# Reordering of the first half's q/k/v preparation, halo projection and value projection around the attention steps

A Trainium2 kernel in Tile, reviewed for correctness before it was run.

## The reference

~~~python
import jax, jax.numpy as jnp
from jax import lax
import numpy as np
D_MODEL = 1024
BATCH = 1
SEQ = 1024
DEPTH = 1
CHUNK = 128
GM_GROUPS = 8
GM_WIDTH = 512
GM_GROUP_DIM = GM_WIDTH // GM_GROUPS
N_HEADS = 8
N_KV_HEADS = 2
HEAD_DIM = 64
Q_PER_KV = N_HEADS // N_KV_HEADS
Q_WIDTH = N_HEADS * HEAD_DIM
KV_WIDTH = N_KV_HEADS * HEAD_DIM
WINDOW = 128
BLOCK = 128
N_BRANCH = 2
D_FF = ((-(-8 * D_MODEL // 3) + 255) // 256) * 256
IN_WIDTH = 2 * GM_WIDTH + Q_WIDTH + 2 * KV_WIDTH + N_BRANCH * D_MODEL
N_MOD = 6
EPS = 1e-6
NEG_INF = -1e30
kernel_name = "hybrid_gmlp_swa_alibi_adaln_encoder"
def rmsnorm(x, gain):
    xf = x.astype(jnp.float32)
    y = xf * lax.rsqrt(jnp.mean(xf * xf, axis=-1, keepdims=True) + EPS)
    return (y * gain.astype(jnp.float32)).astype(x.dtype)
def alibi_slopes():
    h = jnp.arange(1, N_HEADS + 1, dtype=jnp.float32)
    return jnp.exp2(-8.0 * h / N_HEADS)
def gmlp_branch(u, v, v_gain, w_s, b_s):
    b, s, _ = u.shape
    u = jax.nn.gelu(u)
    v = rmsnorm(jax.nn.gelu(v), v_gain)
    v = v.reshape(b, s // CHUNK, CHUNK, GM_GROUPS, GM_GROUP_DIM)
    mixed = jnp.einsum('gts,bnsgc->bntgc', w_s, v) + b_s.T[None, None, :, :, None]
    return u * mixed.reshape(b, s, GM_WIDTH)
def window_attention_branch(q, k, v, q_gain, k_gain, sink):
    b, s, _ = q.shape
    nb = s // BLOCK
    q = rmsnorm(q.reshape(b, s, N_HEADS, HEAD_DIM), q_gain)
    k = rmsnorm(k.reshape(b, s, N_KV_HEADS, HEAD_DIM), k_gain)
    v = v.reshape(b, s, N_KV_HEADS, HEAD_DIM)
    qb = q.reshape(b, nb, BLOCK, N_KV_HEADS, Q_PER_KV, HEAD_DIM)
    def band(t):
        tp = jnp.pad(t, ((0, 0), (BLOCK, BLOCK), (0, 0), (0, 0)))
        tp = tp.reshape(b, nb + 2, BLOCK, N_KV_HEADS, HEAD_DIM)
        return jnp.concatenate([tp[:, :-2], tp[:, 1:-1], tp[:, 2:]], axis=2)
    kb, vb = band(k), band(v)
    logits = jnp.einsum('bnqkgd,bnskd->bnkgqs', qb, kb).astype(jnp.float32) * (HEAD_DIM ** -0.5)
    qi = jnp.arange(BLOCK)[:, None]
    kj = jnp.arange(3 * BLOCK)[None, :]
    dist = jnp.abs(kj - BLOCK - qi)
    kpos = jnp.arange(nb)[:, None] * BLOCK - BLOCK + jnp.arange(3 * BLOCK)[None, :]
    valid = (dist <= WINDOW)[None] & ((kpos >= 0) & (kpos < s))[:, None, :]
    slopes = alibi_slopes().reshape(N_KV_HEADS, Q_PER_KV)
    bias = -slopes[:, :, None, None] * dist.astype(jnp.float32)[None, None]
    logits = jnp.where(valid[None, :, None, None], logits + bias[None, None], NEG_INF)
    sink_logit = jnp.broadcast_to(
        sink.astype(jnp.float32).reshape(1, 1, N_KV_HEADS, Q_PER_KV, 1, 1),
        logits.shape[:-1] + (1,))
    probs = jax.nn.softmax(jnp.concatenate([logits, sink_logit], axis=-1), axis=-1)[..., :-1]
    out = jnp.einsum('bnkgqs,bnskd->bnqkgd', probs.astype(vb.dtype), vb)
    return out.reshape(b, s, Q_WIDTH)
def hybrid_layer(x, c, w_ada, b_ada, norm1_g, w_in, gm_v_g, gm_w_s, gm_b_s,
                 q_norm_g, k_norm_g, attn_sink, w_a, w_b, w_o, norm2_g,
                 w_ffn_in, w_ffn_out):
    mod = jax.nn.silu(c) @ w_ada + b_ada
    sh1, sc1, gt1, sh2, sc2, gt2 = jnp.split(mod[:, None, :], N_MOD, axis=-1)
    h = rmsnorm(x, norm1_g) * (1.0 + sc1) + sh1
    z = h @ w_in
    cuts = np.cumsum([GM_WIDTH, GM_WIDTH, Q_WIDTH, KV_WIDTH, KV_WIDTH, D_MODEL]).tolist()
    u, v, q, k, va, gate_a, gate_b = jnp.split(z, cuts, axis=-1)
    a_out = gmlp_branch(u, v, gm_v_g, gm_w_s, gm_b_s) @ w_a
    b_out = window_attention_branch(q, k, va, q_norm_g, k_norm_g, attn_sink) @ w_b
    merged = jax.nn.sigmoid(gate_a) * a_out + jax.nn.sigmoid(gate_b) * b_out
    x = x + gt1 * (merged @ w_o)
    h2 = rmsnorm(x, norm2_g) * (1.0 + sc2) + sh2
    f_gate, f_up = jnp.split(h2 @ w_ffn_in, 2, axis=-1)
    x = x + gt2 * ((jax.nn.silu(f_gate) * f_up) @ w_ffn_out)
    return x
def setup_inputs(seed: int = 0) -> dict:
    key = jax.random.key(seed)
    ks = jax.random.split(key, 20)
    f32 = jnp.float32
    def nrm(k, shape, scale):
        return jax.random.normal(k, shape, f32) * scale
    def gain(k, shape):
        return 1.0 + 0.02 * jax.random.normal(k, shape, f32)
    L, D = DEPTH, D_MODEL
    return {
        "x": nrm(ks[0], (BATCH, SEQ, D), 1.0),
        "c": nrm(ks[1], (BATCH, D), 1.0),
        "w_ada": nrm(ks[2], (L, D, N_MOD * D), 0.5 * D ** -0.5),
        "b_ada": nrm(ks[3], (L, N_MOD * D), 0.02),
        "norm1_g": gain(ks[4], (L, D)),
        "w_in": nrm(ks[5], (L, D, IN_WIDTH), D ** -0.5),
        "gm_v_g": gain(ks[6], (L, GM_WIDTH)),
        "gm_w_s": nrm(ks[7], (L, GM_GROUPS, CHUNK, CHUNK), CHUNK ** -0.5),
        "gm_b_s": gain(ks[8], (L, GM_GROUPS, CHUNK)),
        "q_norm_g": gain(ks[9], (L, HEAD_DIM)),
        "k_norm_g": gain(ks[10], (L, HEAD_DIM)),
        "attn_sink": nrm(ks[11], (L, N_HEADS), 0.5),
        "w_a": nrm(ks[12], (L, GM_WIDTH, D), GM_WIDTH ** -0.5),
        "w_b": nrm(ks[13], (L, Q_WIDTH, D), Q_WIDTH ** -0.5),
        "w_o": nrm(ks[14], (L, D, D), D ** -0.5),
        "norm2_g": gain(ks[15], (L, D)),
        "w_ffn_in": nrm(ks[16], (L, D, 2 * D_FF), D ** -0.5),
        "w_ffn_out": nrm(ks[17], (L, D_FF, D), D_FF ** -0.5),
    }
def reference(x, c, w_ada, b_ada, norm1_g, w_in, gm_v_g, gm_w_s, gm_b_s,
              q_norm_g, k_norm_g, attn_sink, w_a, w_b, w_o, norm2_g,
              w_ffn_in, w_ffn_out):
    for l in range(DEPTH):
        x = hybrid_layer(x, c, w_ada[l], b_ada[l], norm1_g[l], w_in[l], gm_v_g[l],
                         gm_w_s[l], gm_b_s[l], q_norm_g[l], k_norm_g[l], attn_sink[l],
                         w_a[l], w_b[l], w_o[l], norm2_g[l], w_ffn_in[l], w_ffn_out[l])
    return x
_drawn_inputs = setup_inputs
def setup_inputs(seed=0):
    import zlib
    import numpy as np
    out = dict(_drawn_inputs(seed))
    spreads = {}
    factors = {'b_ada': 2.792,
     'norm1_g': 8.0,
     'gm_v_g': 8.0,
     'gm_b_s': 8.0,
     'q_norm_g': 8.0,
     'k_norm_g': 8.0,
     'attn_sink': 8.0,
     'norm2_g': 8.0}
    for name, (base, spread) in spreads.items():
        noise = np.random.default_rng([zlib.crc32(name.encode()), seed]).standard_normal(out[name].shape)
        drawn = base * np.exp(spread * noise) if base else spread * noise
        out[name] = __import__('jax').numpy.asarray(drawn.astype(out[name].dtype))
    for name, factor in factors.items():
        out[name] = (out[name] * factor).astype(out[name].dtype)
    return out
~~~

## The kernel before

This version passed the check below.

Parts that the change does not touch are left out, as marked.

~~~python
from contextlib import ExitStack
import concourse.bass as bass
import concourse.tile as tile
from concourse import mybir
from concourse.masks import make_identity
from concourse._compat import with_exitstack
F32 = mybir.dt.float32
F32R = mybir.dt.float32r
BF16 = mybir.dt.bfloat16
AF = mybir.ActivationFunctionType
ALU = mybir.AluOpType
AX = mybir.AxisListType
PSUM = bass.MemoryType.PSUM
P = 128
D = 1024
S = 1024
KT = D // P
HALF = 512
NT = HALF // P
NB = S // P
GW = 512
GROUPS = 8
HD = 64
NH = 8
NKV = 2
QPK = NH // NKV
DFF = 2816
NF = DFF // P
EPS = 1e-6
NEG = -1e30
UNIT = 1024
FA, FB, FC = 2, 1, 4
# ... lines 33 to 56 left out
):
# ... lines 58 to 70 left out
    V, A, G, T = (Engine(e) for e in (nc.vector, nc.scalar, nc.gpsimd, nc.tensor))
    pool = lambda name, bufs=1, **kw: tc.tile_pool(name=name, bufs=bufs, **kw)
# ... lines 73 to 78 left out
    dram = ctx.enter_context(tc.tile_pool(name="dram", bufs=1, space=bass.MemoryType.DRAM))
# ... lines 80 to 86 left out
    def mm_bank():
        return psum.tile([P, 512], F32, tag="mm", name=nm("mm"))
    def at_bank():
        return psum.tile([P, 512], F32, tag="at", name=nm("at"))
    def tmp(dt=F32):
        return t2.tile([P, 512], dt, tag="t2", name=nm("t2"))
    def stream(tag):
        return t2.tile([P, 512], F32, tag=tag, name=nm(tag), bufs=2)
    def midt(dt, shape):
        return mid.tile([P, 2048], dt, tag="mid", name=nm("mid")).rearrange(
            "p (a b) -> p a b", a=shape
        )
    def hid():
        return hpool.tile([P, 2048], F32R, tag="h", name=nm("h")).rearrange(
# ... lines 101 to 103 left out
    def jt(dt, shape):
        return jpools[0].tile([P, 2048], dt, tag="j", name=nm("j")).rearrange(
            "p (a b) -> p a b", a=shape
        )
    def sm(n, name):
        return small.tile([P, n], F32, tag=name, name=nm(name))
    def load(dst, src):
        tc.keep_in_program_order(nc.sync.dma_start(dst, src))
    def store(dst, src):
        return nc.gpsimd.dma_start(dst, src)
    def after(ins, prev):
        if prev is not None:
            tc.add_manual_dep(
# ... lines 117 to 120 left out
    def raw_unit(src):
        r = wpool.tile([P, UNIT], F32, tag="raw", name=nm("raw"))
# ... lines 123 to 125 left out
    def unit(src, eng=None, raw=None, behind=(None, None)):
        r = raw if raw is not None else raw_unit(src)
        h = wpool.tile([P, UNIT], F32R, tag="wh", name=nm("wh"))
        l = wpool.tile([P, UNIT], F32R, tag="wl", name=nm("wl"))
# ... lines 130 to 137 left out
    ident = const.tile([P, P], F32, tag="ident", name="ident")
    make_identity(nc, ident)
    identr = const.tile([P, P], F32R, tag="identr", name="identr")
    V.tensor_copy(identr, ident)
    ones = const.tile([P, P], F32, tag="ones", name="ones")
    V.memset(ones, 1.0)
    zeros = const.tile([P, P], F32R, tag="zeros", name="zeros")
    V.tensor_scalar(zeros, ones, 0.0, None, op0=ALU.mult)
    nhalf = const.tile([P, 16], F32, tag="nhalf", name="nhalf")
    V.memset(nhalf, -0.5)
    epsc = const.tile([P, 1], F32, tag="epsc", name="epsc")
    V.memset(epsc, EPS)
    cc = const.tile([P, 72], F32, tag="cc", name="cc")
    bada, g1c, g2c, bsT = cc[:, :48], cc[:, 48:56], cc[:, 56:64], cc[:, 64:72]
    badap = const.tile([P, 48], F32, tag="badap", name="badap")
    def load_cond():
        crow = wpool.tile([P, UNIT], F32, tag="raw", name="crow")[:80, :P]
        load(crow, c)
        return crow
    silu_t = const.tile([P, 32], F32, tag="silu_t", name="silu_t")[:, :KT]
    mod = const.tile([P, 48], F32, tag="mod", name="mod")
    acc_mod = const.tile([P, 48], F32, tag="acc_mod", name="acc_mod")
# ... lines 160 to 186 left out
    x1d = dram.tile([D, S], F32, tag="x1d", name="x1d")
    NP = NF // 2
    wS = dram.tile([NP, P, 4 * HALF], F32, tag="wS", name="wS")
    tA = dram.tile([NP, P, 4 * HALF], F32, tag="tA", name="tA")
    tB = dram.tile([NP, P, 4 * HALF], F32, tag="tB", name="tB")
    rows_d = lambda n, name, w=HALF: dram.tile([n, P, w], F32, tag=name, name=name)
    x0d, x1sd, pd = rows_d(KT, "x0d"), rows_d(KT, "x1sd"), rows_d(KT, "pd", 2048)
    silu_d = dram.tile([P, D], F32, tag="silu_d", name="silu_d")
# ... lines 195 to 198 left out
    silu_c = cpool.tile([P, D], F32, tag="c", name="silu_c")
    rows = apool.tile([P, GW + 2 * HD + NH], F32, tag="rows", name="rows")
    vgain, gq, gk = rows[:, :GW], rows[:, GW : GW + HD], rows[:, GW + HD : GW + 2 * HD]
    sinkb = rows[:, GW + 2 * HD :]
    gqk = apool.tile([P, HD], F32, tag="gqk", name="gqk")
    nsink = apool.tile([P, NH], F32, tag="nsink", name="nsink")
    bias = apool.tile([P, NH, 384], BF16, tag="bias", name="bias")
# ... lines 206 to 223 left out
    kbuf = apool.tile([P, 2, NKV, 5 * P], F32R, tag="kbuf", name="kbuf")
    def open_bank(bank, one, zero):
        T.matmul(bank, zero, one.unsqueeze(1).to_broadcast([P, 4, P]), start=True, stop=False)
    def rstd(sums, n, r):
# ... lines 228 to 241 left out
    def ss_tile():
        return small.tile([P, 640], F32, tag="ss", name=nm("ss"), bufs=1)
    rcol = [const.tile([P, 5], F32, tag=f"rcol{i}", name=f"rcol{i}") for i in range(4)]
# ... lines 245 to 277 left out
    def v_tile(ps):
        vt = attp.tile([P, 2, P], F32R, tag="vt", name=nm("vt"), bufs=5)
# ... lines 280 to 290 left out
    def k_transpose(i, kds):
# ... lines 292 to 300 left out
        V.tensor_tensor(kbuf[:, 1, :, cols], src, kbuf[:, 0, :, cols].bitcast(F32), op=ALU.subtract)
    def q_norm(q):
        qq = tmp()
        A.activation(qq, q, AF.Square)
# ... lines 305 to 313 left out
    def q_split(q):
        q3 = q.rearrange("p (h d) -> p h d", d=HD)
        out = []
        for g in range(2):
            qg = q3[:, g * 4 : g * 4 + 4, :]
            qhl = attp.tile([P, 512], F32R, tag="pt", name=nm("qhl"), bufs=6)
# ... lines 320 to 322 left out
        return out
    def q_transpose(qhls, qdst, bank=at_bank):
        for g, qhl in enumerate(qhls):
            pt = bank()
# ... lines 327 to 335 left out
    def scores(b, koff, kv, qs):
# ... lines 337 to 341 left out
        for j in range(QPK):
# ... lines 343 to 346 left out
            lb = attp.tile([P, 384], F32, tag="lb", name=nm("lb"), bufs=8)[:, :n]
# ... lines 348 to 366 left out
    def transposed(lbs):
        pts = []
        for c in range(0, lbs[0].shape[-1], P):
# ... lines 370 to 372 left out
            pH = attp.tile([P, 512], F32R, tag="pt", name=nm("pH"), bufs=6)
            pL = attp.tile([P, 512], F32R, tag="pt", name=nm("pL"), bufs=6)
# ... lines 375 to 392 left out
    EARLY = 6
    Q = HALF
# ... lines 395 to 474 left out
    nshb = const.tile([P, 16], F32, tag="nsh", name="nsh")
# ... lines 476 to 487 left out
    def block_part(name, k, src, kind, bias=None):
# ... lines 489 to 495 left out
        return lambda: V.scalar_tensor_tensor(out=l, in0=src, scalar=bias, in1=h.bitcast(F32),
                                              op0=ALU.add, op1=ALU.subtract)
    def block_sums(k, part, kinds, cast=None, last_low=None):
        a0, a1, b0, b1 = (chunk[x] for x in ("a0", "a1", "b0", "b1"))
        col = lambda t, i: t[:, i : i + 1]
# ... lines 501 to 545 left out
    def gate_load(d, q=None):
# ... lines 547 to 549 left out
        raws[d] = tuple(wpool.tile([P, UNIT], F32, tag="raw", name=nm("raw")) for _ in range(2))
# ... lines 551 to 560 left out
    def begin_split(src, n=UNIT):
        h, l = (wpool.tile([P, UNIT], F32R, tag=x, name=nm(x)) for x in ("wh", "wl"))
# ... lines 563 to 578 left out
    GSTEP = ((0, 0, "B11", 0), (1, 0, "T3", 1), (0, 1, "B21", 0), (2, 0, "T2", 2),
# ... lines 580 to 619 left out
    def half(hf):
        base = hf * NT
        koff = 0 if hf == 0 else NT - 1
        if hf == 0:
# ... lines 624 to 636 left out
            wq0, wu0 = (wpool.tile([P, UNIT], F32, tag="raw", name=nm("raw")) for _ in range(2))
# ... lines 638 to 685 left out
            pair = lambda: [wpool.tile([P, UNIT], F32R, tag=x, name=nm(x)) for x in ("wh", "wl")]
            wq, wu = pair(), pair()
            first_half, second_half = slice(0, 512), slice(512, UNIT)
            def high(w, raw, part):
                A.copy(w[0][:, part], raw[:, part])
            def lower(w, raw, part):
                V.tensor_tensor(w[1][:, part], raw[:, part], w[0][:, part].bitcast(F32),
                                op=ALU.subtract)
            def scaled(k, rb, part=slice(0, HALF)):
                V.scalar_tensor_tensor(out=xt[k][:, part], in0=xt[k][:, part],
                                       scalar=mod[:, SC1 + k : SC1 + k + 1],
# ... lines 697 to 719 left out
        def halo_rows():
# ... lines 721 to 723 left out
            A.activation(sq, raw, AF.Square, accum_out=ms[:, 0:1])
            return rstd(ms[:, 0:1], 1, rcol[0][:, NT:])
        halo_banks, row_low = {}, {}
        halo_banks = {}
        def halo_turned(g):
            pt = halo_banks[g] = at_bank()
            for i in range(4):
                T.transpose(pt[:, i * P : (i + 1) * P], xhb[:, 0, (4 * g + i) * P : (4 * g + i + 1) * P],
                            ident)
        def halo_columns(g):
# ... lines 734 to 741 left out
            V.tensor_tensor(lo, full, hi.bitcast(F32), op=ALU.subtract)
        def kv_tile(t):
            bank = kv_banks[t] = at_bank()
            for k in range(KT):
                w = kvs[k // 4]
                o = slice(k % 4 * 256, k % 4 * 256 + 256)
                hi, lo = chunks(k)[t] if t < NT else (hl4[:, k, :], hl4[:, KT + k, :])
                mm3(bank[:, :256], (hi, lo), (w[0][:, o], w[1][:, o]), k == 0, k == KT - 1)
        kv_banks, kvs = {}, []
        def project_first(ubk):
            r_next = r
            wq_, wu_ = wq, wu
            wq_raw, wu_raw = wq0, wu0
            root_row = None
            for k in range(KT):
                x, (j, odd) = xt[k], divmod(k, 2)
                h, l = (t[k // 4][:, k % 4, :] for t in (hH, hL))
                sh = mod[:, SH1 + k : SH1 + k + 1]
# ... lines 760 to 772 left out
                if odd and k < KT - 1:
                    wu_next = raw_unit(w_u[j + 1])
                elif not odd and k < KT - 2:
                    wq_next = raw_unit(w_q[j + 1])
                elif k >= KT - 2:
                    kv_raws.append(raw_unit(w_kv[k - KT + 2]))
                if k == 3:
# ... lines 780 to 783 left out
                if not k:
                    low()
                elif not odd:
                    lower(wu_, wu_raw, first_half)
                if k < KT - 1:
# ... lines 789 to 798 left out
                    if k < KT - 1:
                        wq_after = pair()
                        A.copy(wq_after[0], wq_next)
                        lower(wq_after, wq_next, first_half)
                if k == 4:
                    root_row = halo_rows()
                if k == 5:
                    load(rows, rowv.partition_broadcast(P))
                    A.activation(xhb[:, 0, :], xhb[:, 0, :], AF.Identity, scale=rcol[0][:, NT:])
                if k > 5:
                    for i in range(4) if k == 6 else range(4, KT):
                        root_row = after(store(x0d[i], xt[i]), root_row)
                if k == KT - 2:
                    kvs.append(unit(None, V, kv_raws[0]))
                if k == KT - 1:
                    w = midt(F32R, 2)
                    kvs.append([w[:, e, :] for e in range(2)])
                    high(kvs[1], kv_raws[1], slice(0, UNIT))
                    lower(kvs[1], kv_raws[1], slice(0, UNIT))
                    build_bias(*base_bias, (6, 7))
                o = slice(odd * 512, odd * 512 + 512)
                sts = chunks(k)
                def product(banks, w, a, b):
                    for t in range(NT):
                        first = banks is ubk and k + a + b == 0
                        T.matmul(banks[t], sts[t][a], w[b][:, o], start=first,
                                 stop=k == KT - 1 and (a, b) == ((0, 1) if banks is ubk else (1, 0)))
                q_group = [(qps, wq_, 0, 0), (qps, wq_, 0, 1), (qps, wq_, 1, 0)]
                u_group = [(ubk, wu_, 0, 0), (ubk, wu_, 1, 0), (ubk, wu_, 0, 1)]
                if k == 0:
                    group = q_group[:2] + u_group[:1] + q_group[2:] + u_group[1:]
                elif k < KT - 1:
                    group = q_group + u_group
                else:
                    group = u_group + q_group
                for n, args in enumerate(group):
                    product(*args)
                    if k == KT - 1 and n == 2:
                        for t in range(NT):
                            A.copy(ut[:, t, :], ubk[t])
                if odd and k < KT - 1:
                    wq_, wq_raw, wu_raw = wq_after, wq_next, wu_next
        kv_raws = []
        if hf == 0:
            ut = midt(F32, NT)
            project_first([at_bank() for _ in range(NT)])
        else:
            qps = [mm_bank() for _ in range(NT)]
            kbk = [at_bank() for _ in range(3)]
            kps = [kbk[t][:, :256] for t in range(nkv)]
            for k in range(KT):
                if k == 0:
                    wq, wk = early.pop(0), early.pop(0)
                if k == 4:
                    wk = unit(None, V, wk_raw)
# ... lines 854 to 860 left out
                oq, ok = (k % 2) * 512, (k % 4) * 256
                q_parts = [(qps[t], sts[t], wq, oq, 512) for t in range(NT)]
                k_parts = [(kps[t], st, wk, ok, 256) for t, st in enumerate(sts[1:])]
                for group in ((q_parts, k_parts) if k == 4 else (q_parts + k_parts,)):
                    for e in range(2):
# ... lines 866 to 871 left out
                if k in (2, 3):
                    ada_half_load(("hs", "xs")[k % 2])
                elif k > 3:
                    ada_half(("hs", "xs")[k % 2] if k < 6 else None, row_low.get(k - 4))
                if k % 2 == 1 and k < KT - 1:
# ... lines 877 to 880 left out
            attention_constants()
        else:
            G.tensor_copy(kbuf[:, :, :, 0 : 2 * P], kbuf[:, :, :, 3 * P : 5 * P].bitcast(F32))
            vts[0], vts[1] = halo_v[3], halo_v[4]
        qs = [midt(F32R, 16), midt(F32R, 16)]
        q_of = lambda t: qs[t // 2][:, (t % 2) * 8 : (t % 2) * 8 + 8, :]
        wvs = [] if hf == 0 else [unit(w_v[0], V)]
        in_order[0] = True
        qraw = midt(F32, 4)
        for t in range(NT):
            (V.tensor_copy if t % 2 else A.copy)(qraw[:, t, :], qps[t])
        def v_product(k):
            wv = wvs[k // 2]
            o = (k % 2) * 512
            for t in range(NT):
                cols = slice(t * P, (t + 1) * P)
                mm3(vps[t], (hH[k // 4][:, k % 4, cols], hL[k // 4][:, k % 4, cols]),
                     (wv[0][:, o : o + 512], wv[1][:, o : o + 512]), k == 0, k == KT - 1)
        srcs = [w_u[k] for k in range(4)] if hf else [w_v[k] for k in range(1, 4)]
        ng = len(srcs)
        srcs += [w_gb[0], w_ga[0], w_gb[1], w_ga[1], w_s]
        srcs += [w_ab[0], w_ab[1]]
        units = []
        ups = []
        gates0 = []
        due = [0]
        def prepare(eng=G):
            if srcs:
                units.append(unit(srcs.pop(0), eng))
                low_of[0] = unit_low[0]
        def begin_unit():
            r = raw_unit(srcs.pop(0))
            h, l = (wpool.tile([P, UNIT], F32R, tag=x, name=nm(x)) for x in ("wh", "wl"))
            A.copy(h, r)
            units.append((h, l))
            return lambda: V.tensor_tensor(l, r, h.bitcast(F32), op=ALU.subtract)
        def prepare_due():
            for _ in range(due[0]):
                prepare()
            due[0] = 0
        def gate_part(wg, pg, ks):
# ... lines 922 to 925 left out
        def gate(wg):
            pg = mm_bank()
            gate_part(wg, pg, range(KT))
            return pg
        def u_filler(k, ts):
            wu = units[k // 2]
            if not ups:
                ups.extend(mm_bank() for _ in range(NT))
            o = (k % 2) * 512
            for t in ts:
                cols = slice(t * P, (t + 1) * P)
                mm3(ups[t], (hH[k // 4][:, k % 4, cols], hL[k // 4][:, k % 4, cols]),
                     (wu[0][:, o : o + 512], wu[1][:, o : o + 512]), k == 0, k == KT - 1)
            if k == KT - 1:
                for t in ts:
                    A.copy(ut[:, t, :], ups[t])
            if k % 2 and ts[-1] == NT - 1:
                due[0] += 1
        def v_filler(k, ts):
            wv = units[(k - 2) // 2]
            o = (k % 2) * 512
            for t in ts:
                cols = slice(t * P, (t + 1) * P)
                mm3(vps[t], (hH[k // 4][:, k % 4, cols], hL[k // 4][:, k % 4, cols]),
                    (wv[0][:, o : o + 512], wv[1][:, o : o + 512]), False, k == KT - 1)
            if k == KT - 1:
                for t in ts:
                    vgs.append(tmp())
                    A.copy(vgs[t], vps[t])
            if k % 2 and ts[-1] == NT - 1:
                due[0] += 1
        def gate_filler(i, ks):
            if ks[0] == 0:
                gates0.append(mm_bank())
            gate_part(units[ng + i], gates0[i], ks)
            if ks[-1] == KT - 1 and i < 2:
                due[0] += 1
        fillers = [(u_filler if hf else v_filler, k, (t, t + 1))
                   for k in range(0 if hf else 2, KT) for t in (0, 2)]
        fillers += [(gate_filler, i, (k, k + 1)) for i in range(4) for k in range(0, KT, 2)]
        def fill(n):
            for _ in range(n):
                if fillers:
                    f = fillers.pop(0)
                    f[0](*f[1:])
        if hf == 0:
            def x_spread():
                bc = spread(rcol[1], NT)
# ... lines 974 to 979 left out
            def x_mod(k):
                if k == 0:
                    t = [hid() for _ in range(4)]
                    h_next.extend((t[::2], t[1::2]))
                if k + 2 < KT:
                    x_load(k + 2)
                if k < KT:
                    xk = xks[k]
                    V.scalar_tensor_tensor(out=xk, in0=xk, scalar=mod[:, SC1 + k : SC1 + k + 1],
                                           in1=next_x["rb"], op0=ALU.mult, op1=ALU.mult)
                    store(x1sd[k], xk)
                    after(A.activation(h_next[0][k // 4][:, k % 4, :], xk, AF.Identity,
                                       bias=mod[:, SH1 + k : SH1 + k + 1]),
                          copies.get(4) if k == KT - 1 else None)
                if k:
                    x_low(k - 1)
            def x_low(k):
                hi, lo = (t[k // 4][:, k % 4, :] for t in h_next)
                V.scalar_tensor_tensor(out=lo, in0=xks.pop(k),
                                       scalar=mod[:, SH1 + k : SH1 + k + 1],
                                       in1=hi.bitcast(F32), op0=ALU.add, op1=ALU.subtract)
        kdt = mid.tile([P, 2048], F32, tag="mid", name=nm("kd")).rearrange(
            "p (t h a d) -> p t h a d", h=NKV, a=2, d=HD)
        turn_k = lambda t, n: k_transpose(t + 2 * hf, [kdt[:, i] for i in range(t, t + n)])
        def q_step(s):
            i, kv = work[s]
            return scores(base + i, koff, kv, qs[i // 2][:, (i % 2) * 8 : (i % 2) * 8 + 8, :])
        work = [(i, kv) for i in range(NT) for kv in range(NKV)]
        nw = len(work)
        if hf == 0:
            kr, raw_of, qr = {}, {}, []
            kraw = lambda t: raw_of[t // 2][:, t % 2 * 256 : t % 2 * 256 + 256]
            def k_evict(t):
                if t % 2 == 0:
                    raw_of[t // 2] = attp.tile([P, 512], F32, tag="pt", name=nm("kraw"), bufs=6)
                (V.tensor_copy if t % 2 else A.copy)(kraw(t), kv_banks.pop(t)[:, :256])
            def k_norm(*ts):
                r = kv_norms([(raw_of[ts[0] // 2], 256 * len(ts))], len(ts))
                for n, t in enumerate(ts):
                    kr[t] = r[:, 2 * n : 2 * n + 2]
            def q_norms(*ts):
                ms, r = sm(16, "part"), sm(16, "part")
                for n, t in enumerate(ts):
                    qq = tmp()
                    A.activation(qq, qraw[:, t, :], AF.Square)
                    V.tensor_reduce(out=ms[:, n * NH : (n + 1) * NH],
                                    in_=qq.rearrange("p (h d) -> p h d", d=HD), axis=AX.X, op=ALU.add)
                V.tensor_scalar(ms, ms, 1.0 / HD, EPS, op0=ALU.mult, op1=ALU.add)
                G.tensor_tensor(r, ms, nhalf, op=ALU.pow)
                qr.extend(r[:, n * NH : (n + 1) * NH] for n in range(len(ts)))
            def q_ready(t):
                q_mult(qraw[:, t, :], qr[t])
                return q_split(qraw[:, t, :])
            def v_split(t):
                vts[t] = halo_v[t] = v_tile(kraw(t)[:, P:])
            def k_put(t):
                k_scale(kraw(t), kr[t], kdt[:, t])
            v_raw = raw_unit(w_v[0])
            kv_tile(0)
            q_norms(0, 1)
            wvs.append(unit(None, V, v_raw))
            kv_tile(1)
            k_evict(0)
            q0 = q_ready(0)
            k_evict(1)
            k_norm(0, 1)
            q_norms(2, 3)
            kv_tile(2)
            q_transpose(q0, q_of(0), mm_bank)
            q0 = q_ready(1)
            v_split(0)
            v_split(1)
            kv_tile(3)
            q_transpose(q0, q_of(1), mm_bank)
            k_put(0)
            k_put(1)
            q0 = q_ready(2)
            prepare(V)
            k_evict(2)
            turn_k(0, 2)
            k_evict(3)
            k_norm(2, 3)
            vps = [mm_bank() for _ in range(NT)]
            v_product(0)
            halo_turned(0)
            A.activation(sm(QPK, "es"), ones[:, :QPK], AF.Exp)
            vH = midt(F32R, GROUPS)
            vL = midt(F32R, GROUPS)
            oH = midt(F32R, 4)
            oL = midt(F32R, 4)
            gH = midt(F32R, 4)
            gL = midt(F32R, 4)
            sc = q_step(0)
            halo_columns(0)
            v_split(2)
            v_split(3)
            k_put(2)
            k_put(3)
            turn_k(2, 2)
            q_transpose(q0, q_of(2), at_bank)
            v_product(1)
            den = exps(*sc, work[0][1])
            halo_turned(1)
            halo_columns(1)
            prepare(V)
            q0 = q_ready(3)
            kv_tile(4)
            q_transpose(q0, q_of(3), at_bank)
            end_unit = begin_unit()
            vgs = []
            vr = sm(NT, "vr")
            def halo_step(s):
                if s == 1:
                    k_evict(4)
                    k_norm(4)
                elif s == 2:
                    v_split(4)
                    k_put(4)
                    turn_k(4, 1)
        else:
            kraw, banks = [], []
            for b in range(3):
                r = attp.tile([P, 512], F32, tag="pt", name=nm("kraw"), bufs=6)
                (V.tensor_copy if b % 2 else A.copy)(r[:, :256], kbk[b][:, :256])
                banks.append((r, 256))
                kraw.append(r[:, :256])
            vps = [mm_bank() for _ in range(NT)]
            wvs.append(unit(w_v[1], V))
            kr = kv_norms(banks, nkv)
            v_product(0)
            qr = [q_norm(qraw[:, t, :]) for t in range(2)]
            for t in range(nkv):
                vts[t + 2 * hf] = v_tile(kraw[t][:, P : 2 * P])
            v_product(1)
            wvs.append(unit(w_v[2], V))
            qr += [q_norm(qraw[:, t, :]) for t in range(2, NT)]
            scale_k = lambda ts: [k_scale(kraw[t], kr[:, 2 * t : 2 * t + 2], kdt[:, t]) for t in ts]
            scale_k((0, 1))
            v_product(2)
            q_mult(qraw[:, 0, :], qr[0])
            v_product(3)
            q0 = q_split(qraw[:, 0, :])
            turn_k(0, 2)
            scale_k(range(2, nkv))
            wvs.append(unit(w_v[3], V))
            q_mult(qraw[:, 1, :], qr[1])
            v_product(4)
            vH = midt(F32R, GROUPS)
            vL = midt(F32R, GROUPS)
# ... lines 1129 to 1133 left out
            for t in range(NT):
                if t == NT - 1:
                    den = exps(*sc, work[0][1])
                    end_unit = begin_unit()
                q_transpose(q0, q_of(t))
                if t < NT - 1:
                    q0 = q_split(qraw[:, t + 1, :])
                    if t < NT - 2:
                        q_mult(qraw[:, t + 2, :], qr[t + 2])
                    if t == NT - 2:
                        A.activation(sm(QPK, "es"), ones[:, :QPK], AF.Exp)
                        sc = q_step(0)
                    v_product(5 + t)
                if t == 0:
                    for i in range(2, nkv, 2):
                        turn_k(i, min(2, nkv - i))
                if t < 2:
                    prepare(V)
            vgs = [tmp() for _ in range(NT)]
            vr = sm(NT, "vr")
            for t in range(NT):
                V.tensor_copy(vgs[t], vps[t])
        pts = None
        for s in range(nw):
            if s:
                prepare_due()
                sc = q_step(s)
                pts = transposed(st)
                den = exps(*sc, work[s][1])
            fill(FA - (hf == 0 and s < 2))
            if hf == 0 and s in (1, 2):
                halo_step(s)
            if hf == 0 and 0 < s < 7:
                x_square(s + 1)
            if hf == 0 and s == 7:
                x_rstd()
            if hf == 0 and s == 5:
                load(silu_d, silu_c)
            normalise(sc[0], sc[2], den)
            if s == 0:
                end_unit()
            st = sc[0]
            if s == nw - 1:
                for vg in vgs:
                    act[0] = after(A.activation(vg, vg, AF.Gelu_apprx_tanh), act[0])
                for t, vg in enumerate(vgs[:3]):
                    V.tensor_tensor_reduce(
                        out=stream("hs"), in0=vg, in1=vg, op0=ALU.mult, op1=ALU.add,
# ... lines 1182 to 1184 left out
                values(base + i, koff, kv, pts, vts, i, oH, oL)
            if s == nw - 1:
                A.activation(stream("hs"), vgs[3], AF.Square, accum_out=vr[:, 3:])
                for vg in vgs[:2]:
                    V.tensor_tensor(vg, vg, vgain, op=ALU.mult)
                V.tensor_scalar(vr, vr, 1.0 / GW, EPS, op0=ALU.mult, op1=ALU.add)
                G.tensor_tensor(vr, vr, nhalf[:, :NT], op=ALU.pow)
            fill(FB)
        pts = transposed(st)
        fill(FC)
        end_unit = begin_unit()
        for vg in vgs[2:]:
            V.tensor_tensor(vg, vg, vgain, op=ALU.mult)
        for t, vg in enumerate(vgs):
            cs = slice(t * HD, (t + 1) * HD)
            v3 = vg.rearrange("p (g d) -> p g d", d=HD)
            A.activation(vH[:, :, cs], v3, AF.Identity, scale=vr[:, t : t + 1])
            V.scalar_tensor_tensor(
                out=vL[:, :, cs], in0=v3, scalar=vr[:, t : t + 1], in1=vH[:, :, cs].bitcast(F32),
                op0=ALU.mult, op1=ALU.subtract)
        end_unit()
        for t in range(NT):
            act[0] = after(A.activation(ut[:, t, :], ut[:, t, :], AF.Gelu_apprx_tanh), act[0])
        i, kv = work[-1]
        values(base + i, koff, kv, pts, vts, i, oH, oL)
        fill(99)
        prepare()
        ws = units[ng + 4]
        for gp in range(GROUPS // 2):
            pg = at_bank()
            for e in range(2):
                g = 2 * gp + e
# ... lines 1217 to 1220 left out
            for e in range(2):
                g = 2 * gp + e
                uu = ut[:, :, g * HD : (g + 1) * HD]
                V.scalar_tensor_tensor(
                    out=uu, in0=pg[:, e * 256 : (e + 1) * 256].rearrange("p (n d) -> p n d", d=HD),
                    scalar=bsT[:, g : g + 1], in1=uu, op0=ALU.add, op1=ALU.mult,
                )
            in_order[0] = False
        def gate_act(pg):
            sg = tmp()
            A.activation(sg, pg, AF.Tanh, scale=0.5)
            return sg
        sgs = [gate_act(pg) for pg in gates0]
        prepare()
        for ct in range(4):
            pt = at_bank()
            for t in range(NT):
                T.transpose(pt[:, t * P : (t + 1) * P], ut[:, t, ct * P : (ct + 1) * P], ident)
            split(pt, gH[:, ct, :], gL[:, ct, :])
        gates = sgs
        wab = units[ng + 5 : ng + 7]
        abr = [raw_unit(w_ab[2 + i]) for i in range(1 + hf)]
        early_raw = []
# ... lines 1244 to 1246 left out
        if hf == 0:
# ... lines 1248 to 1250 left out
            x_load(1)
            jobs.extend((k, lambda k=k: x_mod(k)) for k in range(KT))
            jobs.append((7, lambda: x_mod(KT)))
        else:
# ... lines 1255 to 1258 left out
            for x in ("b0", "a0", "b1", "a1"):
                block_load(0, x)
            jobs.extend((2 * k + p, lambda k=k, p=p: block_sums(
                k, p, kinds, (lambda: gate_prep_b(2)) if k == 3 else None))
                        for k in range(4) for p in range(2) if k + p < 4)
        for d in range(KT):
            in_order[0] = d < 2 or hf == 1 and d > 5
            if 1 - hf <= d < KT - 1 - hf:
                wab.append(unit(None, V, abr.pop(0)))
                if d + 2 + 2 * hf < KT:
                    abr.append(raw_unit(w_ab[d + 2 + 2 * hf]))
# ... lines 1270 to 1272 left out
            if hf and d == 5:
                gate_load(2, store)
            if hf and d == 6:
                gate_prep_a(2)
# ... lines 1277 to 1332 left out
    for d in range(2, KT):
# ... lines 1334 to 1373 left out
        if d > 2:
            if last:
# ... lines 1376 to 1378 left out
                for k in (2, 4):
                    r = wpool.tile([P, UNIT], F32, tag="raw", name=nm("raw"))
# ... lines 1381 to 1503 left out
    def wtiles(n=UNIT):
        h = wpool.tile([P, UNIT], F32R, tag="wh", name=nm("wh"))
        l = wpool.tile([P, UNIT], F32R, tag="wl", name=nm("wl"))
        return h[:, :n], l[:, :n]
    RG, RU, U = {}, {}, {}
    def gate_raw(f):
        r = wpool.tile([P, UNIT], F32, tag="raw", name=nm("raw"))
# ... lines 1511 to 1517 left out
    def load_up(f):
        if f < NF:
            RU[f] = ups[f % 2]
            dma(RU[f], w_up[f])
    def prep(f, u, part):
        g, r, w = RG[f], RU.get(f), sums_of(f)
        if part == 0:
# ... lines 1525 to 1540 left out
    STEPS = ((0, 0, "B11", "a", True), (0, 1, "B21", "b", True), (1, 0, "T2", "a", False),
             (1, 1, "T1", "c", True), (2, 1, "T3", "a", False), (2, 0, "B22", "c", False),
             (3, 0, "T4", "a", False))
    BLK = {"B11": B11, "B21": B21, "T1": T1, "T2": T2}
# ... lines 1545 to 1559 left out
    def hidden_tiles(f):
        e, t = divmod(f, 2)
        if e not in hidden:
            hidden[e] = [mid.tile([P, 2048], F32, tag="mid", name=nm("hid"))]
# ... lines 1564 to 1607 left out
    def hidden_sums(f):
# ... lines 1609 to 1613 left out
        n = o if e < NP - 1 else mid.tile([P, 2048], F32, tag="mid", name=nm("hid"))
# ... lines 1615 to 1628 left out
    def load_out(e):
        wo_raw[e] = mid.tile([P, 2048], F32, tag="mid", name=nm("wo"))
        for t in range(2):
            pool_dma(wo_raw[e][:, t * UNIT : (t + 1) * UNIT], w_out[2 * e + t])
    def out_sums(e, part):
        w = wo_raw[e]
        a11, a21, a12, a22 = (w[:, i * Q : (i + 1) * Q] for i in range(4))
# ... lines 1636 to 1640 left out
    SHA = lambda k: mod[:, SH2 + k : SH2 + k + 1]
# ... lines 1642 to 1698 left out
    PAIR = (
# ... lines 1700 to 1708 left out
    done = [0]
    def prepare(to, n=99):
        while n and done[0] < min(len(parts), 2 * to + 2):
            (f, u), p = parts[done[0]]
# ... lines 1713 to 1719 left out
    OUT = (
# ... lines 1721 to 1731 left out
    def fetch(n):
        if n < len(work):
            i, e = work[n]
            if outp:
                r = outp[0].tile([P, UNIT], F32, tag="raw2", name=nm("raw2"))
            else:
                r = wpool.tile([P, UNIT], F32, tag="raw", name=nm("raw"))
# ... lines 1739 to 1741 left out
    def split_step(n):
        if n < len(work):
            if n % 5 < 3:
                ready[n] = wtiles()
            else:
                ready[n] = [outp[0].tile([P, UNIT], F32R, tag=f"o{x}", name=nm(f"o{x}"), bufs=2)
                            for x in "hl"]
            split2(raws[n], *ready[n])
    AT = ((-1, 2), (7, 12), (9, 15), (14, 18), (24, 30), (30, 36), (36, 42), (42, 48))
# ... lines 1751 to 1755 left out
    with tc.manual_schedule():
        U[4, 0], U[5, 0], U[0, 0], U[1, 0] = early
        buf = mid.tile([P, 2048], F32, tag="mid", name=nm("ws"))
        ws, ups = buf[:, :UNIT], (buf[:, UNIT:], cpool.tile([P, UNIT], F32, tag="c", name="ru"))
        pair = mid.tile([P, 2048], F32, tag="mid", name=nm("pair"))
# ... lines 1761 to 1856 left out
        def put(q, hf, d):
            (dma if (q, hf) == (0, 1) else pool_dma)(
                outT[(4 * q + d) * P : (4 * q + d + 1) * P, hf * HALF : (hf + 1) * HALF],
                acc[q][hf][:, d, :])
        def finish_last(bank, half):
            o = acc[0][1][:, 3, half]
            V.scalar_tensor_tensor(out=o, in0=bank[:, half], scalar=mod[:, GT2 + 3 : GT2 + 4], in1=o,
                                   op0=ALU.mult, op1=ALU.add)
            dma(outT[3 * P : 4 * P, HALF + half.start : HALF + half.stop], o)
        def finish(i, d, bank):
            gt = mod[:, GT2 + d : GT2 + d + 1]
            if i == 0:
# ... lines 1869 to 2000 left out
def kernel(**inputs):
# ... lines 2002 to 2008 left out
    for name, a in _layout(inputs).items():
        arrays[f"in_{name}_dram"] = a
        args.append(nc.dram_tensor(f"in_{name}_dram", a.shape, _mybir.dt.from_np(a.dtype), kind="ExternalInput").ap())
    args.append(nc.dram_tensor("out_0_dram", (1024, 1024), _mybir.dt.float32, kind="ExternalOutput").ap())
# ... lines 2013 to 2018 left out
~~~

## The change

The change shortens the serial stretch between the first projection and the first attention step of the first half. Three k/v tiles are projected back to back while q is evicted and normalised tile by tile. The q, k and v work that only later blocks need moves into a `beside(s)` hook, so that it runs next to attention steps 0 to 3. One more value-projection slice becomes filler work, the `x0d` stores move behind the projection loop, and a `prepare_due()` after the loop supplies the weight unit that the longer filler list needs.

~~~diff
--- before.py
+++ after.py
@@ -804,14 +804,10 @@
                     root_row = halo_rows()
                 if k == 5:
                     load(rows, rowv.partition_broadcast(P))
                     A.activation(xhb[:, 0, :], xhb[:, 0, :], AF.Identity, scale=rcol[0][:, NT:])
-                if k > 5:
-                    for i in range(4) if k == 6 else range(4, KT):
-                        root_row = after(store(x0d[i], xt[i]), root_row)
-                if k == KT - 2:
+                if k == KT - 1:
                     kvs.append(unit(None, V, kv_raws[0]))
-                if k == KT - 1:
                     w = midt(F32R, 2)
                     kvs.append([w[:, e, :] for e in range(2)])
                     high(kvs[1], kv_raws[1], slice(0, UNIT))
                     lower(kvs[1], kv_raws[1], slice(0, UNIT))
@@ -837,8 +833,10 @@
                         for t in range(NT):
                             A.copy(ut[:, t, :], ubk[t])
                 if odd and k < KT - 1:
                     wq_, wq_raw, wu_raw = wq_after, wq_next, wu_next
+            for i in range(KT):
+                root_row = after(store(x0d[i], xt[i]), root_row)
         kv_raws = []
         if hf == 0:
             ut = midt(F32, NT)
             project_first([at_bank() for _ in range(NT)])
@@ -886,9 +884,9 @@
         q_of = lambda t: qs[t // 2][:, (t % 2) * 8 : (t % 2) * 8 + 8, :]
         wvs = [] if hf == 0 else [unit(w_v[0], V)]
         in_order[0] = True
         qraw = midt(F32, 4)
-        for t in range(NT):
+        for t in range(NT if hf else 0):
             (V.tensor_copy if t % 2 else A.copy)(qraw[:, t, :], qps[t])
         def v_product(k):
             wv = wvs[k // 2]
             o = (k % 2) * 512
@@ -941,9 +939,9 @@
                     A.copy(ut[:, t, :], ups[t])
             if k % 2 and ts[-1] == NT - 1:
                 due[0] += 1
         def v_filler(k, ts):
-            wv = units[(k - 2) // 2]
+            wv = units[k // 2 - 1] if k > 1 else wvs[0]
             o = (k % 2) * 512
             for t in ts:
                 cols = slice(t * P, (t + 1) * P)
                 mm3(vps[t], (hH[k // 4][:, k % 4, cols], hL[k // 4][:, k % 4, cols]),
@@ -960,9 +958,9 @@
             gate_part(units[ng + i], gates0[i], ks)
             if ks[-1] == KT - 1 and i < 2:
                 due[0] += 1
         fillers = [(u_filler if hf else v_filler, k, (t, t + 1))
-                   for k in range(0 if hf else 2, KT) for t in (0, 2)]
+                   for k in range(0 if hf else 1, KT) for t in (0, 2)]
         fillers += [(gate_filler, i, (k, k + 1)) for i in range(4) for k in range(0, KT, 2)]
         def fill(n):
             for _ in range(n):
                 if fillers:
@@ -1016,84 +1014,91 @@
             def k_norm(*ts):
                 r = kv_norms([(raw_of[ts[0] // 2], 256 * len(ts))], len(ts))
                 for n, t in enumerate(ts):
                     kr[t] = r[:, 2 * n : 2 * n + 2]
-            def q_norms(*ts):
-                ms, r = sm(16, "part"), sm(16, "part")
-                for n, t in enumerate(ts):
-                    qq = tmp()
-                    A.activation(qq, qraw[:, t, :], AF.Square)
-                    V.tensor_reduce(out=ms[:, n * NH : (n + 1) * NH],
-                                    in_=qq.rearrange("p (h d) -> p h d", d=HD), axis=AX.X, op=ALU.add)
-                V.tensor_scalar(ms, ms, 1.0 / HD, EPS, op0=ALU.mult, op1=ALU.add)
-                G.tensor_tensor(r, ms, nhalf, op=ALU.pow)
-                qr.extend(r[:, n * NH : (n + 1) * NH] for n in range(len(ts)))
-            def q_ready(t):
+            def q_evict(t):
+                (V.tensor_copy if t % 2 else A.copy)(qraw[:, t, :], qps[t])
+            def q_root(t):
+                qr.append(q_norm(qraw[:, t, :]))
+            def q_scale(t):
                 q_mult(qraw[:, t, :], qr[t])
-                return q_split(qraw[:, t, :])
+            def q_halves(t):
+                q0[t] = q_split(qraw[:, t, :])
+            def q_turn(t, bank=at_bank):
+                q_transpose(q0.pop(t), q_of(t), bank)
             def v_split(t):
                 vts[t] = halo_v[t] = v_tile(kraw(t)[:, P:])
             def k_put(t):
                 k_scale(kraw(t), kr[t], kdt[:, t])
+            q0 = {}
             v_raw = raw_unit(w_v[0])
-            kv_tile(0)
-            q_norms(0, 1)
+            for t in range(3):
+                kv_tile(t)
+            q_evict(0)
+            q_evict(1)
+            q_root(0)
+            q_evict(2)
+            q_evict(3)
+            q_root(1)
             wvs.append(unit(None, V, v_raw))
-            kv_tile(1)
             k_evict(0)
-            q0 = q_ready(0)
+            q_scale(0)
+            q_root(2)
             k_evict(1)
+            q_halves(0)
             k_norm(0, 1)
-            q_norms(2, 3)
-            kv_tile(2)
-            q_transpose(q0, q_of(0), mm_bank)
-            q0 = q_ready(1)
+            q_scale(1)
+            q_root(3)
+            k_put(0)
+            k_put(1)
+            q_halves(1)
+            q_turn(0, mm_bank)
             v_split(0)
             v_split(1)
+            q_scale(2)
+            k_evict(2)
             kv_tile(3)
-            q_transpose(q0, q_of(1), mm_bank)
-            k_put(0)
-            k_put(1)
-            q0 = q_ready(2)
-            prepare(V)
-            k_evict(2)
             turn_k(0, 2)
-            k_evict(3)
-            k_norm(2, 3)
+            q_turn(1, mm_bank)
+            halo_turned(0)
             vps = [mm_bank() for _ in range(NT)]
-            v_product(0)
-            halo_turned(0)
             A.activation(sm(QPK, "es"), ones[:, :QPK], AF.Exp)
             vH = midt(F32R, GROUPS)
             vL = midt(F32R, GROUPS)
             oH = midt(F32R, 4)
             oL = midt(F32R, 4)
             gH = midt(F32R, 4)
             gL = midt(F32R, 4)
             sc = q_step(0)
+            v_product(0)
+            k_evict(3)
             halo_columns(0)
-            v_split(2)
-            v_split(3)
-            k_put(2)
-            k_put(3)
-            turn_k(2, 2)
-            q_transpose(q0, q_of(2), at_bank)
-            v_product(1)
             den = exps(*sc, work[0][1])
+            k_norm(2, 3)
+            prepare(V)
+            q_halves(2)
             halo_turned(1)
             halo_columns(1)
-            prepare(V)
-            q0 = q_ready(3)
-            kv_tile(4)
-            q_transpose(q0, q_of(3), at_bank)
-            end_unit = begin_unit()
+            end_unit = lambda: None
             vgs = []
             vr = sm(NT, "vr")
-            def halo_step(s):
-                if s == 1:
+            def beside(s):
+                if s == 0:
+                    k_put(2)
+                    k_put(3)
+                    turn_k(2, 2)
+                    v_split(2)
+                    v_split(3)
+                elif s == 1:
+                    q_turn(2)
+                    q_scale(3)
+                    q_halves(3)
+                    kv_tile(4)
+                elif s == 2:
                     k_evict(4)
                     k_norm(4)
-                elif s == 2:
+                    q_turn(3)
+                elif s == 3:
                     v_split(4)
                     k_put(4)
                     turn_k(4, 1)
         else:
@@ -1160,10 +1165,10 @@
                 sc = q_step(s)
                 pts = transposed(st)
                 den = exps(*sc, work[s][1])
             fill(FA - (hf == 0 and s < 2))
-            if hf == 0 and s in (1, 2):
-                halo_step(s)
+            if hf == 0:
+                beside(s)
             if hf == 0 and 0 < s < 7:
                 x_square(s + 1)
             if hf == 0 and s == 7:
                 x_rstd()
@@ -1190,8 +1195,9 @@
                 V.tensor_scalar(vr, vr, 1.0 / GW, EPS, op0=ALU.mult, op1=ALU.add)
                 G.tensor_tensor(vr, vr, nhalf[:, :NT], op=ALU.pow)
             fill(FB)
         pts = transposed(st)
+        prepare_due()
         fill(FC)
         end_unit = begin_unit()
         for vg in vgs[2:]:
             V.tensor_tensor(vg, vg, vgain, op=ALU.mult)
~~~

## The check

The check is the build for the chip, then a run in the instruction-level simulator with its race detector on. The run must end, and the outputs must be finite and agree with the reference within bounds. The ways it can end:

A. it passes
B. a data race: two accesses to the same memory (SBUF, PSUM or DRAM) that nothing orders, a PSUM bank conflict among them
C. a semaphore race: a wait that different increments can meet, or an increment or clear that is not ordered with a wait and can change what the wait sees
D. deadlock or hang: instructions wait on each other for ever, whether the build finds the cycle, the simulator stops, or the run times out
E. NaN or inf turns up in an output or on the way
F. wrong values: finite, but they differ from the reference by more than the check allows
G. a read of memory that was never written or still holds another tile's data, or an access out of bounds
H. the build refuses the kernel: no space, an operand or instruction that the hardware rules do not allow, or a check of the builder such as low-precision accumulation
I. the chip stops the program with an error

## The review, before the run

**Data order in the first half.** `q_step(0)` and `q_step(1)` need k tiles 0 and 1 and q tile 0, all turned before the loop. `q_step(2)` needs k tile 2, turned in `beside(0)`. `q_step(4)` needs q tile 2 (`beside(1)`) and k tile 3. `q_step(6)` needs q tile 3 (`beside(2)`) and k tile 4 (`beside(3)`). `values` at step s serves `work[s-1]`, and every `v_split` precedes its use. Safe.

**Weight units, first half.** There are now 14 value fillers and 16 gate fillers. The loop consumes indices 0–21. Units 0–5 exist by s = 7, and the new `prepare_due()` supplies unit 6 before gate 3. `begin_unit()` makes unit 7 (`w_s`), then units 8 and 9 follow. `units[k // 2 - 1] if k > 1 else wvs[0]` picks the right weights.

**Weight units, second half.** `due` is also 1 after the loop, so `w_s` becomes unit 8 early. `begin_unit()` makes unit 9, `prepare()` makes unit 10, and the last `prepare()` finds `srcs` empty. The indices hold, with at most three `wh`/`wl` units live.

**PSUM.** `v_product(0)` opens each `vps` bank with start, and the fillers pass `False`. Each group has its own bank, so the has-written rule in the Trainium skill's "PSUM — Partial Sum Buffer" is respected. During `q_step(0)`, `kv_banks[3]` and `halo_banks[0]` hold two `at` banks. If there are four, the scores rotate over two, provided each is evicted per head. `mm` banks are free after the four `q_evict` calls.

**`mid` tiles.** The shown allocations peak at six both before and after: `ut`, the second kv weight, `qraw`, both `qs`, `kdt`. `kv_tile(4)` and `q_halves(3)` free two before `oH` and `oL` are first written.

**`x0d` stores.** They read the same `xt` tiles later, and dependency tracking covers them.

**Tag `pt`, six slots.** `kraw`, `qhl`, `pH` and `pL` all share it. This place deserves the least trust.

- Step 1: `qhl` of tile 2 (2) plus `transposed` for block 0, 256 keys (4), makes 6. `q_turn(2)` then frees two for `q_halves(3)`.
- Step 2: `qhl` of tile 3 (2) plus 4 makes 6. `k_evict(4)` asks for a seventh before `q_turn(3)` is written. TensorE can run those transposes while ScalarE waits, because they need only `at` banks. This one can resolve.
- Step 3: `transposed(st)` now serves `work[2]`, block 1, with 384 keys. Three chunks times `pH` and `pL` make 6. `raw_of[2]` is still live, because `v_split(4)` and `k_put(4)` moved to `beside(3)`, written after `transposed`. Demand is 7 against 6.

The seventh is the last `pL`, a PSUM-minus-SBUF subtraction that presumably runs on VectorE. The five earlier `pH`/`pL` tiles are released only by `values`, which is written behind `turn_k(4, 1)` of `beside(3)`. The sixth slot is released only after `v_split(4)` and `k_put(4)`.

`in_order[0] = True` is in force, and the `Engine` wrapper covers V, A, G and T. If it holds VectorE to program order, and any of the v split or k scaling is on VectorE, those reads sit behind the blocked `pL`. That is a closed cycle.

The old schedule split tile 4 at s = 2, beside only four `pt` tiles, and had the raw tile free before the first six-tile step. Nothing shown raises `bufs=6`.

The left-out `Engine` body, `v_tile` and `k_scale` could break the cycle. It disappears if the order is soft.

**Numerics.** The normalisation moves to `q_norm`, which the second half already uses. No scale changes.

**Chances:** A 0.25, B 0.02, C 0.01, D 0.63, E 0.01, F 0.03, G 0.02, H 0.03, I 0.00.

Forecast: D

## The result

The version deadlocked.

~~~text
DeadlockException: Deadlock detected!
Tile hs_278_1485 (needed by I-1486, InstDMACopy from kernel.py::111) is waiting for a slot of tag 'hs' of pool 't2' (bufs=2); all of that tag's slots are held by hs_224_1280, hs_250_1381.
Tile pL_220_1245 (needed by I-1247, InstTensorTensor from kernel.py::66) is waiting for a slot of tag 'pt' of pool 'attp' (bufs=6); all of that tag's slots are held by kraw_190_1147, pH_213_1226, pH_216_1235, pH_219_1244, pL_214_1227, pL_217_1236.
If the tiles on a line above must be live at the same time, raise bufs= for their tag or give some of them another tag.
  line 2019, in kernel: with _tile.TileContext(nc) as tc:
~~~

## The repair

A later version passed the same check. Against the failing version:

~~~diff
--- before.py
+++ after.py
@@ -305,24 +305,25 @@
         ms = sm(NH, "qms")
         V.tensor_reduce(out=ms, in_=qq.rearrange("p (h d) -> p h d", d=HD), axis=AX.X, op=ALU.add)
         V.tensor_scalar(ms, ms, 1.0 / HD, EPS, op0=ALU.mult, op1=ALU.add)
         r = sm(NH, "qrs")
         G.tensor_tensor(r, ms, nhalf[:, :NH], op=ALU.pow)
         return r
     def q_mult(q, r):
         q3 = q.rearrange("p (h d) -> p h d", d=HD)
         V.tensor_tensor(q3, q3, r.unsqueeze(2).to_broadcast([P, NH, HD]), op=ALU.mult)
-    def q_split(q):
+    def q_split(q, make=None):
         q3 = q.rearrange("p (h d) -> p h d", d=HD)
         out = []
         for g in range(2):
             qg = q3[:, g * 4 : g * 4 + 4, :]
-            qhl = attp.tile([P, 512], F32R, tag="pt", name=nm("qhl"), bufs=6)
+            qhl = (make() if make else
+                   attp.tile([P, 512], F32R, tag="pt", name=nm("qhl"), bufs=6))
             q4 = qhl.rearrange("p (h a d) -> p h a d", a=2, d=HD)
             split(qg, q4[:, :, 0, :], q4[:, :, 1, :])
             out.append(qhl)
         return out
     def q_transpose(qhls, qdst, bank=at_bank):
         for g, qhl in enumerate(qhls):
             pt = bank()
             for j in range(4):
                 T.transpose(pt[:, j * P : (j + 1) * P].bitcast(F32R),
@@ -1002,33 +1003,35 @@
         def q_step(s):
             i, kv = work[s]
             return scores(base + i, koff, kv, qs[i // 2][:, (i % 2) * 8 : (i % 2) * 8 + 8, :])
         work = [(i, kv) for i in range(NT) for kv in range(NKV)]
         nw = len(work)
         if hf == 0:
             kr, raw_of, qr = {}, {}, []
             kraw = lambda t: raw_of[t // 2][:, t % 2 * 256 : t % 2 * 256 + 256]
             def k_evict(t):
-                if t % 2 == 0:
+                if t == NT:
+                    raw_of[t // 2] = tmp()
+                elif t % 2 == 0:
                     raw_of[t // 2] = attp.tile([P, 512], F32, tag="pt", name=nm("kraw"), bufs=6)
                 (V.tensor_copy if t % 2 else A.copy)(kraw(t), kv_banks.pop(t)[:, :256])
             def k_norm(*ts):
                 r = kv_norms([(raw_of[ts[0] // 2], 256 * len(ts))], len(ts))
                 for n, t in enumerate(ts):
                     kr[t] = r[:, 2 * n : 2 * n + 2]
             def q_evict(t):
                 (V.tensor_copy if t % 2 else A.copy)(qraw[:, t, :], qps[t])
             def q_root(t):
                 qr.append(q_norm(qraw[:, t, :]))
             def q_scale(t):
                 q_mult(qraw[:, t, :], qr[t])
             def q_halves(t):
-                q0[t] = q_split(qraw[:, t, :])
+                q0[t] = q_split(qraw[:, t, :], (lambda: tmp(F32R)) if t == NT - 1 else None)
             def q_turn(t, bank=at_bank):
                 q_transpose(q0.pop(t), q_of(t), bank)
             def v_split(t):
                 vts[t] = halo_v[t] = v_tile(kraw(t)[:, P:])
             def k_put(t):
                 k_scale(kraw(t), kr[t], kdt[:, t])
             q0 = {}
             v_raw = raw_unit(w_v[0])
             for t in range(3):
@@ -1053,49 +1056,49 @@
             q_halves(1)
             q_turn(0, mm_bank)
             v_split(0)
             v_split(1)
             q_scale(2)
             k_evict(2)
             kv_tile(3)
             turn_k(0, 2)
             q_turn(1, mm_bank)
+            k_evict(3)
             halo_turned(0)
             vps = [mm_bank() for _ in range(NT)]
             A.activation(sm(QPK, "es"), ones[:, :QPK], AF.Exp)
+            oH = midt(F32R, 4)
+            oL = midt(F32R, 4)
             vH = midt(F32R, GROUPS)
             vL = midt(F32R, GROUPS)
-            oH = midt(F32R, 4)
-            oL = midt(F32R, 4)
             gH = midt(F32R, 4)
             gL = midt(F32R, 4)
             sc = q_step(0)
             v_product(0)
-            k_evict(3)
             halo_columns(0)
             den = exps(*sc, work[0][1])
             k_norm(2, 3)
             prepare(V)
             q_halves(2)
             halo_turned(1)
             halo_columns(1)
             end_unit = lambda: None
             vgs = []
             vr = sm(NT, "vr")
             def beside(s):
                 if s == 0:
+                    q_turn(2)
                     k_put(2)
                     k_put(3)
                     turn_k(2, 2)
                     v_split(2)
                     v_split(3)
                 elif s == 1:
-                    q_turn(2)
                     q_scale(3)
                     q_halves(3)
                     kv_tile(4)
                 elif s == 2:
                     k_evict(4)
                     k_norm(4)
                     q_turn(3)
                 elif s == 3:
                     v_split(4)
@@ -1190,19 +1193,20 @@
                 values(base + i, koff, kv, pts, vts, i, oH, oL)
             if s == nw - 1:
                 A.activation(stream("hs"), vgs[3], AF.Square, accum_out=vr[:, 3:])
                 for vg in vgs[:2]:
                     V.tensor_tensor(vg, vg, vgain, op=ALU.mult)
                 V.tensor_scalar(vr, vr, 1.0 / GW, EPS, op0=ALU.mult, op1=ALU.add)
                 G.tensor_tensor(vr, vr, nhalf[:, :NT], op=ALU.pow)
             fill(FB)
         pts = transposed(st)
-        prepare_due()
+        if hf == 0:
+            prepare_due()
         fill(FC)
         end_unit = begin_unit()
         for vg in vgs[2:]:
             V.tensor_tensor(vg, vg, vgain, op=ALU.mult)
         for t, vg in enumerate(vgs):
             cs = slice(t * HD, (t + 1) * HD)
             v3 = vg.rearrange("p (g d) -> p g d", d=HD)
             A.activation(vH[:, :, cs], v3, AF.Identity, scale=vr[:, t : t + 1])
             V.scalar_tensor_tensor(
~~~

## Which parts matter

Each of these was run through the same check:

- only the part of the repair at lines 314 to 314 (from `def q_split(q):`) of the failing version: deadlocked, as before
- only the part of the repair at lines 1065 to 1068 (from `vH = midt(F32R, GROUPS)`) of the failing version: deadlocked, as before
- only the part of the repair at lines 1092 to 1199 (from `q_turn(2)`) of the failing version: deadlocked, as before
- the repair without its part at lines 319 to 1011 (from `qhl = attp.tile([P, 512], F32R, tag="pt", name=nm("qhl"), bufs=6)`) of the failing version: deadlocked, as before
- the repair without its part at lines 1025 to 1062 (from `q0[t] = q_split(qraw[:, t, :])`) of the failing version: read memory that it had not written, or went out of bounds ("RuntimeError: Attempt to read data for sbuf tensor kraw_104_777 (id: 114) accessed memory that's partially uninitialized")
- the repair without its part at lines 1065 to 1068 (from `vH = midt(F32R, GROUPS)`) of the failing version: passed the check

## Why

**The fault.** Tag `pt` of pool `attp` has six slots, and the change makes seven of its tiles live at once. In `beside`, the step `elif s == 2:` runs `k_evict(4)`, which takes a `pt` tile for the fifth k/v tile. That tile's last readers, `v_split(4)` and `k_put(4)`, now stand under `elif s == 3:`. In the loop body `pts = transposed(st)` comes before `beside(s)`, so a whole `transposed` call lies between the eviction and those readers.

**Which tiles they are.** At s = 3, `st` belongs to `work[2]`, which is block 1. The message lists three `pH` tiles and two `pL` tiles as holders, with `pL_220_1245` waiting. Their numbers run in pairs (213/214, 216/217, 219/220), so this is one call with three chunks, stopped at its last tile.

The sixth holder is `kraw_190_1147`. In the run without the repair's part at lines 1025 to 1062, the half-written tile `kraw_104_777` is the one for k/v tiles 2 and 3. No allocation before it in code order differs, so it should have the same number in the failing version. The next `kraw` in code order comes from `k_evict(4)`.

**The cycle, in code order.**
1. The holder `kraw` is written in `beside(2)`.
2. The waiter, the last `pL`, is requested in `transposed(st)` at s = 3.
3. The readers that would free `kraw` come in `beside(3)`.
4. `values`, which would free the five `pH`/`pL` tiles, comes later still.

The subtraction into `pL` (`InstTensorTensor`) cannot start without a slot. The readers of `kraw` are written behind it, and `values` is written behind `turn_k(4, 1)`, which needs `k_put(4)`. The kernel before the change ran `v_split(4)` and `k_put(4)` at s = 2, so they preceded the first three-chunk call.

**The `hs` line is a consequence.** Its tiles are numbered 224, 250 and 278, all created after the blocked `pL`. The repair changes no line that creates an `hs` tile, and it passes.

**What removes it.** The decisive edit is in `k_evict`: `if t == NT:` with `raw_of[t // 2] = tmp()`. The fifth k/v tile moves to tag `t2`, so at s = 3 only the six `pH`/`pL` tiles need `pt`. This takes the seventh tile out of the cycle.

- The repair without lines 319 to 1011 (the `make` branch and this `k_evict` edit) deadlocked again.
- The repair without lines 1025 to 1062 never passes `make`, so both `qhl` tiles of q tile 3 stay in `pt`. That run nevertheless got past the build, which points to the `k_evict` edit rather than the `qhl` move.
- Its uninitialised read has a separate cause. The new `k_evict(3)` belongs to the omitted part, while the removal of the old call presumably stayed. Half of that `kraw` was then never written before `k_norm(2, 3)`.
- The `oH`/`oL` reordering (lines 1065 to 1068) is neither sufficient nor needed: it deadlocked alone, and the repair passes without it.
- The part at lines 1092 to 1199, with the removal of the old `q_turn(2)` and the `prepare_due()` guard, does not cure alone.

The smallest repair this suggests is the `k_evict` edit alone; it was not run, and the run that got past the build also kept other parts of the repair.

**Not settled.** The bodies of `Engine`, `v_tile`, `k_scale` and `values` are left out. Which engine holds the `kraw` readers back, and by what rule, is therefore inferred. Whether the `prepare_due()` guard or the earlier `q_turn(2)` is needed for anything else was not run separately.

## On a chip

The build stops at the slot cycle, so no program from this version reaches a chip. If the same waits were issued, the engines would wait for each other for ever: the Trainium skill's "Debugging Trainium Hangs" lists an unsatisfiable set of dependencies as a usual cause of a kernel hang.

## The review in hindsight

The review's forecast was right, down to the tile. The deciding step was counting `pt` at s = 3: "Three chunks times `pH` and `pL` make 6. `raw_of[2]` is still live", so "Demand is 7 against 6." It named the last `pL` as the waiter and the moved `v_split(4)` and `k_put(4)` as the readers that come too late. The tool's list of holders matches this exactly.

The review also judged the squeeze at step 2 correctly: "This one can resolve." The `kraw` of `k_evict(4)` did obtain its slot, since it appears among the holders.

Its reservation about the left-out `Engine` body was fair, because the shown lines alone do not fix the order on the engines.

## What to carry to other kernels

When work is moved to a later step of a loop, list every tile of a shared tag that is live at each step, from its first write to its last read in code order, and compare the total with `bufs`. Look at the first trip where a group grows: here the chunks went from two to three and needed all six slots. A tile held across such a call, with its last reader written after the call, can close a cycle when later work is kept behind the blocked instruction. If a deadlock message names two tags, compare the tile numbers: here the later-numbered tag needed no repair.
